# A change to a kernel

A Trainium2 kernel in raw Bass. Each change is traced through the code before it is run; then its result is given, and at the end why.

## The inputs

From the reference program:

~~~python
D_MODEL = 2048
BATCH = 1
SEQ = 256
DEPTH = 2
CHUNK = 64
QBLOCK = 128
N_MEM = 256
EPS = 1e-6
NEG = -1e30
FOX_HEADS = 8
FOX_HEAD_DIM = 128
FOX_WIDTH = FOX_HEADS * FOX_HEAD_DIM
MLA_HEADS = 8
MLA_NOPE = 128
MLA_ROPE = 64
MLA_V = 128
MLA_Q_RANK = 512
MLA_KV_RANK = 256
MLA_WIDTH = MLA_HEADS * MLA_V
ROPE_THETA = 10000.0
GLA_HEADS = 4
GLA_KEY_WIDTH = D_MODEL // 2
GLA_VAL_WIDTH = D_MODEL
GLA_DV = GLA_VAL_WIDTH // GLA_HEADS
GLA_GATE_RANK = 16
GLA_TAU = 16.0
MEM_HEADS = 4
MEM_HEAD_DIM = 128
MEM_WIDTH = MEM_HEADS * MEM_HEAD_DIM
EVEN_SIZES = (FOX_WIDTH, FOX_WIDTH, FOX_WIDTH, FOX_HEADS, FOX_WIDTH,
              MLA_Q_RANK, MLA_KV_RANK, MLA_ROPE, MLA_WIDTH,
              MEM_WIDTH, MEM_WIDTH)
ODD_SIZES = (GLA_KEY_WIDTH, GLA_KEY_WIDTH, GLA_VAL_WIDTH, GLA_GATE_RANK, GLA_VAL_WIDTH,
             MEM_WIDTH, MEM_WIDTH)
EVEN_IN = sum(EVEN_SIZES)
ODD_IN = sum(ODD_SIZES)
EVEN_MIX = FOX_WIDTH + MLA_WIDTH + MEM_WIDTH
N_EVEN = (DEPTH + 1) // 2
~~~

The reference program's inputs, by name, type and shape:

~~~text
x: float32 [1, 256, 2048]
mem: float32 [1, 256, 2048]
positions: int32 [1, 256]
e_norm_w: float32 [1, 2048]
e_w_in: float32 [1, 2048, 6984]
e_fox_b_f: float32 [1, 8]
e_mla_q_norm_w: float32 [1, 512]
e_mla_w_uq: float32 [1, 512, 1536]
e_mla_kv_norm_w: float32 [1, 256]
e_mla_w_ukv: float32 [1, 256, 2048]
e_mem_norm_w: float32 [1, 2048]
e_w_mem_kv: float32 [1, 2048, 1024]
e_w_out: float32 [1, 2560, 2048]
o_norm_w: float32 [1, 2048]
o_w_in: float32 [1, 2048, 7184]
o_gla_w_a2: float32 [1, 16, 1024]
o_gla_b_a: float32 [1, 1024]
o_gla_norm_w: float32 [1, 512]
o_mem_norm_w: float32 [1, 2048]
o_w_mem_kv: float32 [1, 2048, 1024]
o_w_out: float32 [1, 2560, 2048]
final_norm_w: float32 [2048]
~~~

## The kernel

This version passes the check below. Parts that the changes do not touch are left out, as marked.

~~~python
from contextlib import ExitStack
import numpy as np
import concourse.bass as bass
from concourse import mybir
F32 = mybir.dt.float32
F32R = mybir.dt.float32r
BF16 = mybir.dt.bfloat16
I32 = mybir.dt.int32
ALU = mybir.AluOpType
ACT = mybir.ActivationFunctionType
AX = mybir.AxisListType
P = 128
D = 2048
SEQ = 256
TT = SEQ // P
EPS = 1e-6
NEG = -1e30
FOX_H, MLA_H, MEM_H, GLA_H = 8, 8, 4, 4
HD = 128
ROPE = 64
QRANK, KVRANK = 512, 256
MLA_Q, MLA_KV = HD + ROPE, 2 * HD
GLA_DK, GLA_DV = 256, 512
GRANK = 16
TAU = 16.0
CHUNK = 64
MEMW = MEM_H * HD
# ... lines 28 to 33 stand in the diff
E_FF = 3 * FOXW
E_FG = E_FF + FOX_H
E_CQ = E_FG + FOXW
E_CKV = E_CQ + QRANK
# ... lines 38 to 40 left out
O_GA = 2 * GLA_H * GLA_DK + GLA_H * GLA_DV
O_GG = O_GA + GRANK
O_MQ = O_GG + GLA_H * GLA_DV
# ... lines 44 to 54 stand in the diff
def plan_streams():
    full = [2 * c for c in range(8)]
# ... lines 57 to 74 stand in the diff
        Stream("uq", "e_mla_w_uq", [0, 2], [16, 18], pan(0, 3), 0, tr("cq", [0, 2])),
# ... lines 76 to 88 stand in the diff
        x.chunk0, x.panel0 = chunk, panel
        chunk += x.kc * x.n
        panel += x.n
    return s
STREAMS = plan_streams()
AT = {s.name: s for s in STREAMS}
CHUNKS = STREAMS[-1].chunk0 + STREAMS[-1].kc * STREAMS[-1].n
GATES = ("fg", "memg_e", "mg", "gg", "memg_o")
HEADS = ([("fox", h, 0) for h in range(FOX_H)] + [("mem", h, 0) for h in range(MEM_H)]
         + [("mla", h, 0) for h in range(MLA_H)] + [("mem", h, 1) for h in range(MEM_H)])
V_MEM0, V_MLA, V_MEM1 = FOX_H, FOX_H + MEM_H, FOX_H + MEM_H + MLA_H
NH = len(HEADS)
NORMS = ["mem", "x_e", "cq", "ckv", "x_o"] + [f"gla{i}" for i in range(GLA_H * TT)] + ["final"]
def plan_schedule():
    at = []
    def put(n, step, *arg):
        at.append((n, len(at), step, arg))
    def transposes(stage, js, first, per=2):
        for i, j in enumerate(js):
            put(first + i // per, "T", stage, j)
    def head(v, n, b=1, d=3, e=4):
        put(n, "A", v)
        put(n + b, "B", v)
# ... lines 112 to 118 stand in the diff
    put(c, "sq", "x_e")
    for j in range(16):
        put(c + j // 2, "S", "x_e", j)
# ... lines 122 to 136 stand in the diff
    transposes("mix_e", range(16, 20), c + 5)
    put(c + 3, "kr")
# ... lines 139 to 144 left out
    for i in range(4):
        last = c + 4 * i + 3
        put(last + (i < 3), "sq", "x_o", i)
        if i < 3:
# ... lines 149 to 171 stand in the diff
def plan_banks():
    tp, sc = {}, {}
    def tp_use(*key):
        tp[key] = len(tp)
# ... lines 176 to 183 stand in the diff
                tp_use("Ar", *arg)
        elif step == "B":
# ... lines 186 to 188 left out
        elif step in ("G0", "G1"):
# ... lines 190 to 194 left out
TP, SC = plan_banks()
# ... lines 196 to 200 left out
PANEL_OF = {s.chunk0 + s.kc * (i + 1) - 1: (s, i) for s in STREAMS for i in range(s.n)}
def lin(a, coef, q):
# ... lines 203 to 213 stand in the diff
        top = (nc.sbuf_base + 63) // 64 * 64
        def region(nbytes):
            nonlocal top
            at = top
            top += (nbytes + 63) // 64 * 64
            return at
        def place(name, shape, dt=F32, at=None):
            if at is None:
                at = region(int(np.prod(shape[1:])) * (2 if dt == BF16 else 4))
            return nc.alloc_sbuf_tensor_at(name, shape, dt, offset=at)
        xres = place("xres", [P, TT, D])
# ... lines 225 to 250 left out
        proj_at = region(32 * KB)
        proj = place("proj", [P, TT, 4096], F32, proj_at)
        mem_t = place("mem_t", [P, D // P, SEQ], F32, proj_at)
        mem_rows = place("mem_rows", [P, TT, D], F32, proj_at + 16 * KB)
        x_t = place("x_t", [P, D // P, SEQ], F32, proj_at + 16 * KB)
        mk = [place(f"mk{i}", [P, TT, MEMW], F32, region_1 + (16 + 20 * i) * KB) for i in range(2)]
        gain_row = place("gain_row", [P, D], F32, proj_at)
# ... lines 258 to 260 left out
        mv = [place(f"mv{i}", [P, TT, MEMW], F32, mv_at[i]) for i in range(2)]
# ... lines 262 to 268 stand in the diff
        c_pos = place("c_pos", [P, SEQ], F32R, c_at)
        c_neg = place("c_neg", [P, SEQ], F32R, c_at + KB)
        q_rot_t = [place(f"q_rot_t{i}", [P, SEQ], F32, c_at + KB * i) for i in range(2)]
# ... lines 272 to 287 stand in the diff
        pos_f = place("pos_f", [P, TT])
        ssq = place("ssq", [P, len(NORMS), TT, 4])
        rms = place("rms", [P, len(NORMS), TT])
        rms_half = place("rms_half", [P, len(NORMS), TT])
        ntmp = place("ntmp", [P, TT, 4])
# ... lines 293 to 300 stand in the diff
        fz, fa, fs, fp = (place(f"fox_{n}", [FOX_H, SEQ], F32, s0 + 12 * KB + KB * i) for i, n in enumerate("zasp"))
        t_ang, t_n = (place(f"trig_{n}", [P, TT, ROPE // 2], F32, s0 + 18 * KB + KB * i)
# ... lines 303 to 312 stand in the diff
        acc = [bank[0:2], bank[2:4]]
# ... lines 314 to 317 left out
        def sem(name):
# ... lines 319 to 325 stand in the diff
        hi_ready, lo_ready = sem("hi_ready"), sem("lo_ready")
        chunk_used = sem("chunk_used")
        acc_free = [sem(f"acc_free{i}") for i in range(2)]
        tanh_ready = sem("tanh_ready")
        tp_ready = sem("tp_ready")
        tp_free = [sem(f"tp_free{i}") for i in range(2)]
        t_hi_ready = sem("t_hi_ready")
# ... lines 333 to 335 left out
        consts_ready, masks_ready, sel_ready = sem("consts_ready"), sem("masks_ready"), sem("sel_ready")
        sq_ready, rms_ready = sem("sq_ready"), sem("rms_ready")
        angle_ready, trig_ready = sem("angle_ready"), sem("trig_ready")
        rope_k_ready, rope_q_ready = sem("rope_k_ready"), sem("rope_q_ready")
        fox_abs_ready, fox_exp_ready, c_ready = sem("fox_abs_ready"), sem("fox_exp_ready"), sem("c_ready")
        gla_log_ready, gla_cum_ready, gla_exp_ready = (
            sem("gla_log_ready"), sem("gla_cum_ready"), sem("gla_exp_ready"))
        gla_end_ready, gla_decay_ready = sem("gla_end_ready"), sem("gla_decay_ready")
# ... lines 344 to 350 stand in the diff
            def link(ins):
                count[0] += 1
                ins.then_inc(s, 1)
                eng.wait_ge(s, count[0])
# ... lines 355 to 357 left out
        def wait_evac(eng, name, i=None):
            s = AT[name]
            m = s.panel0 + (s.n - 1 if i is None else i)
            eng.wait_ge(acc_free[m % 2], 2 * (m // 2) + 2)
# ... lines 362 to 396 left out
        def values(v, k):
            kind, h, layer = HEADS[v]
# ... lines 399 to 406 left out
            return {"fox": MIX_FOX, "mla": MIX_MLA, "mem": MIX_MEM}[kind] + h * HD
# ... lines 408 to 419 stand in the diff
            if s.name in ("mem_e", "mem_o"):
                layer = int(s.name == "mem_o")
                if i == 1:
# ... lines 423 to 433 stand in the diff
        def run_streams(eng, chunk, side_work, lag):
            def side(s, i, c, q):
                back = c - lag
                if q is None:
                    side_work(s.chunk0 + i * s.kc + back, None)
# ... lines 439 to 445 stand in the diff
                            side(s, i, c, q)
                        chunk(s, i, c, q)
                        if not lag:
# ... lines 449 to 458 stand in the diff
                        i += 1
            for n in range(CHUNKS - lag, CHUNKS + 1):
                side_work(n, None)
        def chunk_no(s, i, c, q):
# ... lines 463 to 490 stand in the diff
                        sp.dma_start(mem_rows[:, t, :],
                                     t_in["mem"][0, t * P:(t + 1) * P, :]).then_inc(mem_rows_in, 16)
                if n == 13:
                    sp.wait_ge(sq_ready, 1)
                    sp.dma_start(x_t[:, :, :], t_in["x_t"].rearrange("(k p) m -> p k m", p=P)).then_inc(x_t_in, 16)
# ... lines 496 to 502 stand in the diff
                    sp.wait_ge(gla_out_ready, GLA_H * TT)
# ... lines 504 to 513 stand in the diff
            g = nc.gpsimd
# ... lines 515 to 557 left out
            norm(3, 1, KVRANK)
# ... lines 559 to 565 stand in the diff
                                  proj[:, t, kc:kc + H2], proj[:, t, kc + H2:kc + ROPE],
# ... lines 567 to 586 left out
            for i in range(GLA_H * TT):
# ... lines 588 to 590 left out
                g.tensor_tensor(rms[:, k + i, 0:1], ntmp[:, 0, 2:3], rms[:, 4, i % TT:i % TT + 1],
                                ALU.mult).then_inc(rms_ready, 1)
            norm(len(NORMS) - 1, 4, D)
        @block.scalar
# ... lines 595 to 609 stand in the diff
                if n >= RING:
                    act.wait_ge(chunk_used, chunk_no(s, i, c, q) - RING + 1)
                a.activation(slot(hi, s, i, c), slot(raw, s, i, c), ACT.Copy).then_inc(hi_ready, 1)
# ... lines 613 to 661 left out
            def step_t(stage, j):
                u = TP["T", stage, j]
                act.wait_ge(tp_ready, u + 1)
                if stage == "mix_o" and j == 0:
                    act.wait_ge(sel_ready, 1)
                a.activation(act_hi[region_of(stage)][:, slot_of(stage, j), :], tp("T", stage, j)[:, 0:SEQ],
# ... lines 668 to 681 stand in the diff
                kind, h, _ = HEADS[v]
                scale = float((HD + ROPE) ** -0.5 if kind == "mla" else HD ** -0.5)
                if v >= 2:
                    act.wait_ge(score_ready, v - 1)
                act.wait_ge(tp_ready, TP["A", v] + 1)
# ... lines 687 to 693 left out
                if ("Ar", v) in TP:
# ... lines 695 to 697 left out
                    a.activation(q_rot_t[h // 2 % 2][:, :], tp("Ar", v)[:, 0:SEQ], ACT.Copy,
                                 scale=scale).then_inc(tp_free[TP["Ar", v] % 2], 1)
            def step_b(v):
# ... lines 701 to 704 left out
                elif v >= d:
                    act.wait_ge(tp_ready, TP["D", v - d] + 1)
                for t, c, n in spans(v):
# ... lines 708 to 716 stand in the diff
                if h:
# ... lines 718 to 732 left out
            def step_ge(h):
                u = TP["Ge", h]
                act.wait_ge(tp_ready, u + 1)
                a.activation(g_ke[:, :], tp("Ge", h)[:, 0:GLA_DK], ACT.Copy).then_inc(tp_free[u % 2], 1)
            def step_go(h, t):
                i = TT * h + t
                act.wait_ge(gla_out_ready, i + 1)
# ... lines 740 to 746 stand in the diff
                    move_out(*PANEL_OF[n], q)
# ... lines 748 to 751 left out
            for step, arg in BEFORE:
# ... lines 753 to 784 stand in the diff
                if n >= RING:
                    dve.wait_ge(chunk_used, chunk_no(s, i, c, q) - RING + 1)
                d.tensor_tensor(slot(lo, s, i, c), slot(raw, s, i, c), slot(hi, s, i, c).bitcast(F32),
                                ALU.subtract).then_inc(lo_ready, 1)
# ... lines 789 to 807 left out
                d.scalar_tensor_tensor(act_lo[r][:, at, :], tp("T", stage, j)[:, 0:SEQ], gain_of(stage, j),
                                       act_hi[r][:, at, :].bitcast(F32), ALU.mult,
                                       ALU.subtract).then_inc(tp_free[TP["T", stage, j] % 2], 1)
# ... lines 811 to 816 left out
            def step_mk(layer, i):
                u = TP["mk", layer, i]
                dve.wait_ge(tp_ready, u + 1)
                d.tensor_copy(mkt[layer][:, 2 * i:2 * i + 2, :].rearrange("p h m -> p (h m)"),
                              tp("mk", layer, i)[:, :]).then_inc(tp_free[u % 2], 1)
            def step_kr():
                u = TP["kr",]
# ... lines 824 to 830 stand in the diff
                                ALU.add).then_inc(tp_free[u % 2], 1)
# ... lines 832 to 837 stand in the diff
                link(d.tensor_tensor(fs[:, :], fs[:, :], fa[:, :], ALU.mult))
                link(d.tensor_tensor(fa[:, :], fs[:, :], fs[:, :], ALU.mult))
                link(d.tensor_scalar(fp[:, :], fa[:, :], 1.0 / 17, None, ALU.mult))
# ... lines 841 to 846 stand in the diff
                link(d.tensor_tensor_scan(fp[:, :], fa[:, :], fz[:, :], 0.0, ALU.mult, ALU.add))
                dve.wait_ge(masks_ready, 1)
                link(d.tensor_copy(c_pos[:, :], c_zero[:, :]))
                link(d.tensor_copy(c_pos[0:FOX_H, :], fp[:, :]))
                link(d.tensor_tensor(c_pos[32:32 + FOX_H, :], fp[:, :], c_pos[0:FOX_H, :].bitcast(F32),
                                     ALU.subtract))
                link(d.tensor_scalar(c_neg[:, :], c_pos[:, :].bitcast(F32), -1.0, None, ALU.mult))
                d.tensor_copy(ident_b[:, :], ident[:, :])
                d.tensor_copy(sel[:, :], sel_f[:, :]).then_inc(c_ready, 1)
            def step_b(v):
                dve.wait_ge(score_ready, v + 1)
                for t, c, n in spans(v):
                    last = d.tensor_reduce(neg_max[:, v, t:t + 1], sc("B", v)[:, c:c + n], AX.X, ALU.max,
                                           negate=True)
# ... lines 861 to 866 left out
                d.tensor_copy(pt_of(v)[:, 0:n], tp("D", v)[:, 0:n]).then_inc(tp_free[u % 2], 1)
# ... lines 868 to 878 left out
                    last = d.scalar_tensor_tensor(g, sc("B", v)[:, t * P:(t + 1) * P], rinv[:, v, t:t + 1], g,
                                                  ALU.mult, ALU.mult)
# ... lines 881 to 884 left out
                d.tensor_copy(ga_t[:, :], tp("gaT")[0:GRANK, 0:SEQ]).then_inc(tp_free[u % 2], 1)
# ... lines 886 to 905 left out
                d.scalar_tensor_tensor(g_qd[:, :], tp("Gq", h)[:, :], float(GLA_DK ** -0.5), g_ep[:, :],
                                       ALU.mult, ALU.mult).then_inc(tp_free[u % 2], 1)
# ... lines 908 to 918 left out
                link(d.tensor_tensor(g_a[:, :], tp("Gk", h)[:, :], g_a[:, :], ALU.mult))
# ... lines 920 to 925 left out
                d.tensor_tensor(g_en[:, :], tp("Gk", h)[:, :], g_en[:, :], ALU.mult).then_inc(tp_free[u % 2], 1)
# ... lines 927 to 933 left out
                d.tensor_copy(g_att[0:CHUNK, :, CHUNK:P], b[0:CHUNK, :, CHUNK:P]).then_inc(sc_free[SC["Ga", h] % 2], 1)
# ... lines 935 to 939 left out
            def step_go(h, t):
                i = TT * h + t
                k = NORMS.index("gla0") + i
                dve.wait_ge(rms_ready, k + 1)
                g = gate[1][:, t, h * GLA_DV:(h + 1) * GLA_DV]
                d.scalar_tensor_tensor(g, sc("Go", h, t)[:, :], rms[:, k, 0:1], g, ALU.mult,
                                       ALU.mult).then_inc(sc_free[SC["Go", h, t] % 2], 1)
# ... lines 947 to 954 stand in the diff
                    move_out(*PANEL_OF[n], q)
# ... lines 956 to 959 left out
            for step, arg in BEFORE:
                if step in steps:
                    steps[step](*arg)
# ... lines 963 to 972 stand in the diff
            pe.wait_ge(consts_ready, 1)
            def tr(dst, src):
                return nc.tensor.transpose(dst, src, ident[:, :])
# ... lines 976 to 985 left out
            def project(s, i, c, q):
                w = s.cols[i][1]
                m = s.panel0 + i
                if c == 0 and m >= 2:
                    pe.wait_ge(acc_free[m % 2], lin(2 * (m // 2), 2, q))
                if i == 0 and s.ready and q is None:
                    for key in s.ready(c):
                        if key in S_INDEX:
                            pe.wait_ge(staged_lo, S_INDEX[key] + 1)
# ... lines 995 to 1003 stand in the diff
                        xl = act_lo[s.act][:, k, t * P:(t + 1) * P]
# ... lines 1005 to 1009 left out
            def step_t(stage, j):
# ... lines 1011 to 1030 left out
            def step_mk(layer, i):
                b = take_tp("mk", layer, i)
                wait_evac(pe, "mem_o" if layer else "mem_e", 0)
                for h in range(2):
                    for t in range(TT):
# ... lines 1036 to 1046 stand in the diff
                pe.wait_ge(rope_k_ready, 1)
                for z in range(2):
# ... lines 1049 to 1052 left out
            def step_a(v):
                kind, h, layer = HEADS[v]
# ... lines 1055 to 1109 left out
            def step_e(v):
                wait_tp_free(pe, "D", v)
# ... lines 1112 to 1114 left out
                              start=(k == 0), stop=(i + 1 == len(bl) or bl[i + 1][0] != t))
# ... lines 1116 to 1124 stand in the diff
                wait_tp_free(pe, "gaT")
                pe.wait_ge(wa2_in, 16)
                for kk in range(2):
                    c = h * GLA_DK + kk * P
                    last = mm(b[:, kk * SEQ:(kk + 1) * SEQ], wa2[:, c:c + P], ga_t[:, :], start=True, stop=True)
# ... lines 1130 to 1137 stand in the diff
                        last = tr(b[:, kk * SEQ + t * P:kk * SEQ + (t + 1) * P], proj[:, t, c:c + P])
# ... lines 1139 to 1145 left out
            def step_ga(h):
# ... lines 1147 to 1156 left out
                last.then_inc(gla_att_ready, 1)
# ... lines 1158 to 1163 stand in the diff
                wait_tp_free(pe, "Ge", h)
# ... lines 1165 to 1168 left out
            def step_g1(h):
# ... lines 1170 to 1173 left out
                for kk in range(2):
                    wait_tp_free(pe, "Gs", h, kk)
# ... lines 1176 to 1182 stand in the diff
                     "G0": step_g0, "G1": step_g1}
# ... lines 1184 to 1192 left out
WEIGHTS = ["x", "mem", "e_w_in", "e_fox_b_f", "e_mla_w_uq", "e_mla_w_ukv", "e_w_mem_kv", "e_w_out",
           "o_w_in", "o_gla_w_a2", "o_w_mem_kv", "o_w_out", "final_norm_w"]
def kernel(**inputs):
    import concourse.bacc as bacc
    from concourse.bass_utils import run_bass_kernel_spmd
    arrays = {name: np.ascontiguousarray(inputs[name]) for name in WEIGHTS}
    def columns(name):
        return np.asarray(inputs[name])[0].reshape(-1, P).T
    arrays["gains"] = np.ascontiguousarray(np.concatenate([columns(n) for n in (
        "e_norm_w", "o_norm_w", "e_mem_norm_w", "o_mem_norm_w", "e_mla_q_norm_w", "e_mla_kv_norm_w",
        "o_gla_norm_w", "o_gla_b_a")], axis=1))
# ... lines 1204 to 1213 stand in the diff
    t_in = {name: nc.dram_tensor(f"in_{name}", a.shape, mybir.dt.from_np(a.dtype), kind="ExternalInput").ap()
# ... lines 1215 to 1219 left out
~~~

## The check

Each version is built for the chip and then run in the instruction-level simulator with its race detector on. The run must end, and the outputs must be finite and agree with the reference within bounds. A version can fail by a data race, a semaphore race, a deadlock, NaN or inf, wrong values, a read of memory that it has not written, or a refusal by the build. The simulator fills memory that was never written with NaN and refuses most reads of bytes that still belong to an earlier tile.

## Change 1, to the kernel above

~~~diff
--- before.py
+++ after.py
@@ -28,6 +28,9 @@
 FOXW = FOX_H * HD
 MIX = 2560
 MIX_KT = MIX // P
+CKVW = KVRANK + ROPE + FOX_H
+MQGA = MEMW + GRANK
+MEM_T_CUT = (0, 2, 4, 8, 12, 16)
 RING = 4
 LAG = 4
 PW = 512
@@ -44,11 +47,13 @@
 O_MEMG = O_MQ + MEMW
 G_E, G_O, G_EM, G_OM, G_CQ, G_CKV, G_GLA, G_BA = 0, 16, 32, 48, 64, 68, 70, 74
 G_COLS = 82
+KR_AT = 3 * FOXW + QRANK + KVRANK
+FF_AT = KR_AT + ROPE
+KR_SCRATCH = FF_AT + FOX_H
 MIX_FOX, MIX_MLA, MIX_MEM = 0, FOXW, 2 * FOXW
 class Stream:
-    def __init__(self, name, w, ktiles, slots, cols, act, ready=None, per=2):
+    def __init__(self, name, w, ktiles, slots, cols, act, ready=None):
         self.name, self.w, self.ktiles, self.slots, self.cols = name, w, ktiles, slots, cols
-        self.per = per
         self.act, self.ready = act, ready
         self.kc = len(ktiles)
         self.n = len(cols)
@@ -57,18 +62,16 @@
     pan = lambda c0, n: [(c0 + PW * i, PW) for i in range(n)]
     def tr(stage, js):
         return lambda c: [(stage, js[c]), (stage, js[c] + 1)]
-    def all_of(stage):
-        return lambda c: [(stage, j) for j in range(16)]
     out1 = [0, 2, 4, 6, 16, 18]
     out2 = [8, 10, 12, 14]
+    first_o = [16, 18, 0, 2, 4, 6, 8, 10]
     s = [
         Stream("mem_e", "e_w_mem_kv", full, full, pan(0, 2), 0, tr("mem_e", full)),
         Stream("mem_o", "o_w_mem_kv", full, full, pan(0, 2), 1, tr("mem_o", full)),
         Stream("fox", "e_w_in", full, full, pan(0, 6), 0, tr("x_e", full)),
-        Stream("ff", "e_ff_w", [0], [0], [(0, FOX_H)], 0, per=16),
         Stream("fg", "e_w_in", full, full, pan(E_FG, 2), 0),
         Stream("cq", "e_w_in", full, full, pan(E_CQ, 1), 0),
-        Stream("ckv", "e_w_in", full, full, [(E_CKV, KVRANK + ROPE)], 0),
+        Stream("ckv", "e_ckv_ff", full, full, [(0, CKVW)], 0),
         Stream("mq_e", "e_w_in", full, full, pan(E_MQ, 1), 0),
         Stream("memg_e", "e_w_in", full, full, pan(E_MEMG, 1), 0),
         Stream("mg", "e_w_in", full, full, pan(E_MG, 2), 0),
@@ -76,13 +79,12 @@
         Stream("ukv", "e_mla_w_ukv", [0], [12], pan(0, 4), 0, tr("ckv", [0])),
         Stream("out1_e", "e_w_out", out1, out1, pan(0, 4), 0, tr("mix_e", out1)),
         Stream("out2_e", "e_w_out", out2, out2, pan(0, 4), 0, tr("mix_e", out2)),
-        Stream("ga", "o_ga_w", [0], [0], [(0, GRANK)], 1, all_of("x_o"), per=16),
+        Stream("mq_o", "o_mq_ga", full, full, [(0, MQGA // 2), (MQGA // 2, MQGA // 2)], 1, tr("x_o", full)),
+        Stream("memg_o", "o_w_in", full, full, pan(O_MEMG, 1), 1),
         Stream("gqkv", "o_w_in", full, full, pan(0, 8), 1),
         Stream("gg", "o_w_in", full, full, pan(O_GG, 4), 1),
-        Stream("mq_o", "o_w_in", full, full, pan(O_MQ, 1), 1),
-        Stream("memg_o", "o_w_in", full, full, pan(O_MEMG, 1), 1),
-        Stream("out1_o", "o_w_out", full, full, pan(0, 4), 1, tr("mix_o", full)),
-        Stream("out2_o", "o_w_out", [16, 18], [16, 18], pan(0, 4), 1, tr("mix_o", [16, 18])),
+        Stream("out1_o", "o_w_out", first_o, first_o, pan(0, 4), 1, tr("mix_o", first_o)),
+        Stream("out2_o", "o_w_out", [12, 14], [12, 14], pan(0, 4), 1, tr("mix_o", [12, 14])),
     ]
     chunk = panel = 0
     for x in s:
@@ -112,7 +114,7 @@
         put(n + d, "D", v)
         put(n + e, "E", v)
     for j in range(16):
-        put(j // 2 - LAG - 1, "S", "mem_e", j)
+        put(j // 2 - LAG - (j < 2), "S", "mem_e", j)
         put(4 + j // 2, "S", "mem_o", j)
     put(3, "sq", "mem")
     c = AT["mem_o"].chunk0
@@ -122,15 +124,17 @@
     for i in range(2):
         put(c + 3 + i, "mk", 0, i)
         put(c + 12 + i, "mk", 1, i)
-    c = AT["fg"].chunk0
-    put(c + 5, "ffT")
+    put(AT["fg"].chunk0 + 2, "trig")
     c = AT["ckv"].chunk0
     put(c + 1, "sq", "cq")
     transposes("cq", range(4), c + 2)
     c = AT["mq_e"].chunk0
     put(c + 1, "sq", "ckv")
-    for v in range(FOX_H + MEM_H):
-        head(v, c - 1 + (5 * v + 1) // 2)
+    for i in range(3):
+        put(c + (0, 1, 2)[i], "ff", i)
+    head(0, c + 1, b=2)
+    for v in range(1, FOX_H + MEM_H):
+        head(v, c + 1 + (5 * v + 1) // 2)
     c = AT["uq"].chunk0
     transposes("ckv", range(2), c, 1)
     transposes("mix_e", range(8), c + 1)
@@ -149,23 +153,23 @@
             transposes("x_o", range(4 * i, 4 * i + 4), last + 1)
     for j in range(12, 16):
         put(last, "T", "x_o", j)
-    c = AT["gqkv"].chunk0
+    c = AT["memg_o"].chunk0
     put(c + 1, "gaT")
+    for i in range(MEM_H):
+        head(V_MEM1 + i, c + 5 + 3 * i)
     c = AT["gg"].chunk0
+    transposes("mix_o", range(16, 20), c - 2)
     for h in range(GLA_H):
-        n = c + 11 * h
+        n = c + 8 * h
         put(n, "Gz", h)
         for i, step in enumerate(("Gq", "Gk", "Ge", "Ga", "G0", "G1")):
             put(n + 4 + i, step, h)
     c = AT["out1_o"].chunk0
-    for j in range(4):
-        put(c - 1, "T", "mix_o", j)
-    transposes("mix_o", range(4, 16), c)
-    for i in range(MEM_H):
-        head(V_MEM1 + i, c + 1 + 4 * i)
-    transposes("mix_o", range(16, 20), AT["out2_o"].chunk0 - 4)
+    transposes("mix_o", range(12), c - 1)
+    transposes("mix_o", range(12, 16), c + 6)
     for i in range(4):
-        put(AT["out2_o"].chunk0 + 2 * i + 2, "sq", "final", i)
+        put(AT["out2_o"].chunk0 + 2 * i + 1, "y", i)
+        put(AT["out2_o"].chunk0 + 2 * i + 1, "sq", "final", i)
     at.sort()
     return [(n, step, arg) for n, _, step, arg in at]
 SCHEDULE = plan_schedule()
@@ -176,8 +180,10 @@
     def sc_use(*key):
         sc[key] = len(sc)
     for _, step, arg in SCHEDULE:
-        if step in ("T", "mk", "ffT", "kr", "gaT", "Gz", "Gq", "Gk", "Ge", "D"):
+        if step in ("T", "mk", "kr", "gaT", "Gz", "Gq", "Gk", "Ge", "D"):
             tp_use(step, *arg)
+        elif step == "ff" and arg[0] == 0:
+            tp_use("ffT")
         elif step == "A":
             tp_use(step, *arg)
             if HEADS[arg[0]][0] == "mla" and HEADS[arg[0]][1] % 2 == 0:
@@ -203,11 +209,14 @@
     return a if q is None else q * coef + a
 def looped(s):
     if s.n < 6 or s.kc % 2:
-        return 0
-    pairs = (s.n - 1) // 2
-    first = s.chunk0 + s.kc
+        return 0, 0
+    begin = 1 if s.n == 6 else 2
+    pairs = (s.n - 2) // 2
+    if begin == 2:
+        pairs -= 1
+    first = s.chunk0 + begin * s.kc
     assert not [n for n in AFTER if first - LAG <= n < first + pairs * 2 * s.kc], s.name
-    return pairs
+    return begin, pairs
 def build(nc, t_in, out):
     with ExitStack() as ctx:
         KB = 1024
@@ -262,7 +271,7 @@
         wa2 = place("wa2", [GRANK, GLA_H * GLA_DK], F32, mk_at[0])
         p1 = place("p1", [P, 2 * SEQ], F32, mv_at[0])
         pt1 = place("pt1", [P, 2 * SEQ], F32, mv_at[0] + 2 * KB)
-        mq = place("mq", [P, TT, MEMW])
+        mq = place("mq", [P, TT, MQGA])
         th_at = region(4 * KB)
         th = [place(f"tanh{i}", [P, PW], F32, th_at + 2 * KB * i) for i in range(TT)]
         c_at = region(2 * KB)
@@ -272,16 +281,17 @@
         qk1 = [place(f"qk1_{i}", [P, SEQ], F32, c_at + KB * i) for i in range(2)]
         junk = place("junk", [P, PW], BF16)
         ident = place("ident", [P, P])
-        ident_b = place("ident_b", [P, P], BF16)
-        fox_mask = place("fox_mask", [P, P], BF16)
-        mla_mask = place("mla_mask", [P, P], BF16)
+        layer_0_at = region(KB)
+        ident_b = place("ident_b", [P, P], BF16, layer_0_at)
+        fox_mask = place("fox_mask", [P, P], BF16, layer_0_at + KB // 4)
+        mla_mask = place("mla_mask", [P, P], BF16, layer_0_at + KB // 2)
+        cos = place("cos", [P, TT, ROPE // 2], F32, layer_0_at + 3 * KB // 4)
         gla_mask = place("gla_mask", [P, CHUNK])
         gains = place("gains", [P, G_COLS])
         half_gla = place("half_gla", [P, GLA_DV // P])
         sel_f = place("sel_f", [P, FOX_H])
         sel = place("sel", [P, FOX_H], F32R)
         fbias = place("fbias", [FOX_H, 1])
-        cos = place("cos", [P, TT, ROPE // 2])
         sin = place("sin", [P, TT, ROPE // 2])
         freq = place("freq", [P, ROPE // 2])
         pos_i = place("pos_i", [P, TT], I32)
@@ -293,8 +303,6 @@
         mhalf = place("mhalf", [P, TT])
         half_pi = place("half_pi", [P, 1])
         ones = place("ones", [P, 1])
-        ff = place("ff", [P, TT, FOX_H])
-        ga = place("ga", [P, TT, GRANK])
         neg_max = place("neg_max", [P, NH, TT])
         rsum = place("rsum", [P, NH, TT])
         rinv = place("rinv", [P, NH, TT])
@@ -303,10 +311,10 @@
                       for i, n in enumerate("an"))
         rope_a, rope_b = (place(f"rope_{n}", [P, MLA_H, ROPE // 2], F32, proj_at + 14 * KB + KB * i)
                           for i, n in enumerate("ab"))
-        kr_a, kr_b = (place(f"kr_{n}", [P, ROPE // 2], F32, proj_at + (4096 + 3904 + 64 * i) * 4)
+        kr_a, kr_b = (place(f"kr_{n}", [P, ROPE // 2], F32, proj_at + (4096 + KR_SCRATCH + 64 * i) * 4)
                       for i, n in enumerate("ab"))
         c_zero = place("c_zero", [P, SEQ], BF16, c_at + KB)
-        ga_t = place("ga_t", [GRANK, SEQ], F32, c_at)
+        ga_t = place("ga_t", [GRANK, SEQ], F32, layer_0_at)
         reset = place("reset", [P, 2 * SEQ], BF16, s1 + 19 * KB)
         assert top <= nc.sbuf_usable_end, (top, nc.sbuf_usable_end)
         bank = [ctx.enter_context(nc.psum_tensor(f"bank{i}", [P, PW], F32)) for i in range(8)]
@@ -319,7 +327,7 @@
             return ctx.enter_context(nc.semaphore(name))
         mem_rows_in, x_in, small_in, wa2_in, row_in, out_done = map(
             sem, ("mem_rows_in", "x_in", "small_in", "wa2_in", "row_in", "out_done"))
-        mem_t_in = [sem(f"mem_t_in{i}") for i in range(4)]
+        mem_t_in = [sem(f"mem_t_in{i}") for i in range(len(MEM_T_CUT) - 1)]
         x_t_in = sem("x_t_in")
         staged_hi, staged_lo = sem("staged_hi"), sem("staged_lo")
         raw_in = [sem(f"raw_in{i}") for i in range(RING)]
@@ -344,7 +352,8 @@
         gla_q_ready, gla_ops_ready, gla_att_ready = (
             sem("gla_q_ready"), sem("gla_ops_ready"), sem("gla_att_ready"))
         gla_out_ready = sem("gla_out_ready")
-        final_ready = sem("final_ready")
+        y_ready, left_ready, right_ready = sem("y_ready"), sem("left_ready"), sem("right_ready")
+        gains_in = sem("gains_in")
         act_step, dve_step, pool_step = sem("act_step"), sem("dve_step"), sem("pool_step")
         def linker(eng, s):
             count = [0]
@@ -408,12 +417,12 @@
         gate_panels = [(s, i) for s in STREAMS if s.name in GATES for i in range(s.n)]
         gate_index = {(s.name, i): k for k, (s, i) in enumerate(gate_panels)}
         def gate_dst(s, i):
-            layer = 0 if s.chunk0 < AT["ga"].chunk0 else 1
+            layer = 0 if s.chunk0 < AT["mq_o"].chunk0 else 1
             c = {"fg": MIX_FOX, "mg": MIX_MLA, "memg_e": MIX_MEM, "gg": 0, "memg_o": MIX_MEM}[s.name] + i * PW
             return gate[layer][:, :, c:c + PW]
         def norm_of(s):
             return NORMS.index({"e_w_mem_kv": "mem", "o_w_mem_kv": "mem", "e_w_in": "x_e", "o_w_in": "x_o",
-                                "e_ff_w": "x_e", "o_ga_w": "x_o",
+                                "e_ckv_ff": "x_e", "o_mq_ga": "x_o",
                                 "e_mla_w_uq": "cq", "e_mla_w_ukv": "ckv"}[s.w])
         def copy_dst(s, i, t, q):
             w = s.cols[0][1]
@@ -423,11 +432,7 @@
                     return mv[layer][:, t, :]
                 return mk[layer][:, t, :]
             if s.name in ("mq_e", "mq_o"):
-                return mq[:, t, :]
-            if s.name == "ff":
-                return ff[:, t, :]
-            if s.name == "ga":
-                return ga[:, t, :]
+                return mq[:, t, i * w:(i + 1) * w]
             base = {"fox": 0, "gqkv": 0, "uq": 0, "ukv": MLA_H * MLA_Q, "cq": 3 * FOXW,
                     "ckv": 3 * FOXW + QRANK}[s.name]
             return proj[:, t, bass.ds(lin(base + i * PW, 2 * PW, q), w)]
@@ -439,7 +444,7 @@
                 elif back in (-1, s.kc - 1):
                     side_work(s.chunk0 + i * s.kc + back, q)
             for s in STREAMS:
-                pairs = looped(s)
+                begin, pairs = looped(s)
                 def panel(i, q):
                     for c in range(s.kc):
                         if lag:
@@ -449,10 +454,10 @@
                             side(s, i, c, q)
                 i = 0
                 while i < s.n:
-                    if i == 1 and pairs:
+                    if i == begin and pairs:
                         with eng.Fori(0, pairs) as q:
-                            panel(1, q)
-                            panel(2, q)
+                            panel(begin, q)
+                            panel(begin + 1, q)
                         i += 2 * pairs
                     else:
                         panel(i, None)
@@ -463,28 +468,26 @@
             return lin(s.chunk0 + i * s.kc + c, 2 * s.kc, q)
         def slot(ring, s, i, c):
             n, w = s.chunk0 + i * s.kc + c, s.cols[i][1]
-            return ring[:, n % RING, 0:s.per * w].rearrange("p (k n) -> p k n", k=s.per)
+            return ring[:, n % RING, 0:2 * w].rearrange("p (k n) -> p k n", k=2)
         block = ctx.enter_context(nc.Block())
         @block.sync
         def _(sp):
             def load_mem_t(i):
-                sp.dma_start(mem_t[:, 4 * i:4 * i + 4, :],
-                             t_in["mem_t"][4 * P * i:4 * P * (i + 1), :].rearrange("(k p) m -> p k m", p=P)
+                k0, k1 = MEM_T_CUT[i], MEM_T_CUT[i + 1]
+                sp.dma_start(mem_t[:, k0:k1, :],
+                             t_in["mem_t"][P * k0:P * k1, :].rearrange("(k p) m -> p k m", p=P)
                              ).then_inc(mem_t_in[i], 16)
             def load(s, i, c, q):
                 n = s.chunk0 + i * s.kc + c
                 if n >= RING:
                     sp.wait_ge(lo_ready, chunk_no(s, i, c, q) - RING + 1)
                 c0, w = s.cols[i]
-                if s.per == 2:
-                    kt = s.ktiles[c]
-                    src = t_in[s.w][0, kt * P:(kt + 2) * P, bass.ds(lin(c0, 2 * PW, q), w)]
-                    src = src.rearrange("(k p) n -> p k n", p=P)
-                else:
-                    src = t_in[s.w]
+                kt = s.ktiles[c]
+                src = t_in[s.w][0, kt * P:(kt + 2) * P, bass.ds(lin(c0, 2 * PW, q), w)]
+                src = src.rearrange("(k p) n -> p k n", p=P)
                 sp.dma_start(slot(raw, s, i, c), src).then_inc(raw_in[n % RING], 16)
             def side_work(n, q):
-                if 0 <= n < 3:
+                if 0 <= n < len(MEM_T_CUT) - 2:
                     load_mem_t(n + 1)
                 if n == 4:
                     for t in range(TT):
@@ -496,7 +499,7 @@
                 if n == 17:
                     for t in range(TT):
                         sp.dma_start(xres[:, t, :], t_in["x"][0, t * P:(t + 1) * P, :]).then_inc(x_in, 16)
-                if n == AT["ga"].chunk0 - 4:
+                if n == AT["mq_o"].chunk0:
                     sp.wait_ge(score_ready, V_MLA)
                     sp.dma_start(wa2[:, :], t_in["o_gla_w_a2"][0]).then_inc(wa2_in, 16)
                 if n == AT["out2_o"].chunk0 - 8:
@@ -504,10 +507,13 @@
                     sp.dma_start(gain_row[:, :], t_in["final_norm_w"].partition_broadcast(P)).then_inc(row_in, 16)
             load_mem_t(0)
             run_streams(sp, load, side_work, 0)
+            half = D // 2
             for t in range(TT):
-                sp.wait_ge(final_ready, t + 1)
-                sp.dma_start(out[0, t * P:(t + 1) * P, :], y[:, t, :]).then_inc(out_done, 16)
-            sp.wait_ge(out_done, 16 * TT)
+                for i, ready in enumerate((left_ready, right_ready)):
+                    sp.wait_ge(ready, t + 1)
+                    sp.dma_start(out[0, t * P:(t + 1) * P, i * half:(i + 1) * half],
+                                 y[:, t, i * half:(i + 1) * half]).then_inc(out_done, 16)
+            sp.wait_ge(out_done, 16 * 2 * TT)
         @block.gpsimd
         def _(pool):
             link = linker(pool, pool_step)
@@ -559,7 +565,7 @@
             pool.wait_ge(trig_ready, 1)
             link(g.memset(k_rot[:, :, :, :, :], 0.0))
             wait_evac(pool, "ckv")
-            kc = 3 * FOXW + QRANK + KVRANK
+            kc = KR_AT
             for t in range(TT):
                 for z in range(2):
                     last = rotate(k_rot[:, t, z, z, 0:H2], k_rot[:, t, z, z, H2:ROPE],
@@ -595,15 +601,16 @@
         def _(act):
             link = linker(act, act_step)
             a = nc.scalar
-            a.dma_start(gains[:, :], t_in["gains"]).then_inc(small_in, 16)
+            a.dma_start(gains[:, :], t_in["gains"]).then_inc(gains_in, 16)
             a.dma_start(pos_i[:, :], t_in["pos"]).then_inc(small_in, 16)
             a.dma_start(freq[:, :], t_in["freq"]).then_inc(small_in, 16)
             a.dma_start(fbias[:, :], t_in["e_fox_b_f"].rearrange("a h -> h a")).then_inc(small_in, 16)
-            act.wait_ge(angle_ready, 1)
-            act.wait_ge(consts_ready, 1)
-            a.activation(sin[:, :, :], t_ang[:, :, :], ACT.Sin)
-            a.activation(cos[:, :, :], t_n[:, :, :], ACT.Sin, bias=half_pi[:, 0:1],
-                         scale=-1.0).then_inc(trig_ready, 1)
+            def step_trig():
+                act.wait_ge(angle_ready, 1)
+                act.wait_ge(consts_ready, 1)
+                a.activation(sin[:, :, :], t_ang[:, :, :], ACT.Sin)
+                a.activation(cos[:, :, :], t_n[:, :, :], ACT.Sin, bias=half_pi[:, 0:1],
+                             scale=-1.0).then_inc(trig_ready, 1)
             def split_hi(s, i, c, q):
                 n = s.chunk0 + i * s.kc + c
                 act.wait_ge(raw_in[n % RING], lin(16 * (n // RING + 1), 16 * 2 * s.kc // RING, q))
@@ -668,14 +675,15 @@
                              ACT.Copy, scale=gain_of(stage, j)).then_inc(t_hi_ready, 1)
             def step_s(stage, j):
                 if S_INDEX[stage, j] == 0:
-                    act.wait_ge(small_in, 16 * 4)
+                    act.wait_ge(gains_in, 16)
                 src = mem_t
                 if stage == "x_e":
                     act.wait_ge(chunk_used, AT["mem_o"].chunk0)
                     act.wait_ge(x_t_in, 16)
                     src = x_t
                 else:
-                    act.wait_ge(mem_t_in[j // 4], 16)
+                    piece = max(i for i, k in enumerate(MEM_T_CUT) if k <= j)
+                    act.wait_ge(mem_t_in[piece], 16)
                 a.activation(act_hi[int(stage == "mem_o")][:, j, :], src[:, j, :], ACT.Copy,
                              scale=gain_of(stage, j)).then_inc(staged_hi, 1)
             def step_a(v):
@@ -708,9 +716,10 @@
                     last = a.activation(p_of(v)[:, c:c + n], sc("B", v)[:, c:c + n], ACT.Exp,
                                         bias=neg_max[:, v, t:t + 1], accum_out=rsum[:, v, t:t + 1])
                 last.then_inc(exp_ready, 1)
-            def step_ff():
-                act.wait_ge(fox_abs_ready, 1)
-                a.activation(fs[:, :], fa[:, :], ACT.Exp, scale=-1.0).then_inc(fox_exp_ready, 1)
+            def step_ff(part):
+                if part == 0:
+                    act.wait_ge(fox_abs_ready, 1)
+                    a.activation(fs[:, :], fa[:, :], ACT.Exp, scale=-1.0).then_inc(fox_exp_ready, 1)
             def step_gz(h):
                 u = TP["Gz", h]
                 act.wait_ge(tp_ready, u + 1)
@@ -740,7 +749,7 @@
                 act.wait_ge(sq_ready, NORMS.index("gla0") + i)
                 a.activation(junk[:, :], sc("Go", h, t)[:, :], ACT.Square,
                              accum_out=ssq[:, NORMS.index("gla0") + i, 0, 0:1]).then_inc(sq_ready, 1)
-            steps = {"T": step_t, "S": step_s, "A": step_a, "B": step_b, "ffT": step_ff, "Gz": step_gz,
+            steps = {"T": step_t, "S": step_s, "A": step_a, "B": step_b, "ff": step_ff, "trig": step_trig, "Gz": step_gz,
                      "Ge": step_ge, "sq": squares, "G0": lambda h: step_go(h, 0), "G1": lambda h: step_go(h, 1)}
             def side_work(n, q):
                 if n in PANEL_OF:
@@ -753,32 +762,40 @@
                 if step in steps:
                     steps[step](*arg)
             run_streams(act, split_hi, side_work, LAG)
+            k = len(NORMS) - 1
+            act.wait_ge(rms_ready, k + 1)
+            act.wait_ge(y_ready, D // PW)
+            for t in range(TT):
+                a.activation(y[:, t, D // 2:D], y[:, t, D // 2:D], ACT.Copy,
+                             scale=rms[:, k, t:t + 1]).then_inc(right_ready, 1)
         @block.vector
         def _(dve):
             link = linker(dve, dve_step)
             d = nc.vector
-            dve.wait_ge(small_in, 16 * 4)
-            link(d.tensor_copy(pos_f[:, :], pos_i[:, :]))
-            for t in range(TT):
-                last = d.tensor_scalar(t_ang[:, t, :], freq[:, :], pos_f[:, t:t + 1], None, ALU.mult)
-            link(last)
-            link(d.tensor_scalar(t_n[:, :, :], t_ang[:, :, :], float(1 / (2 * np.pi)), None, ALU.mult))
-            magic = float(1.5 * 2 ** 23)
-            link(d.tensor_scalar(t_n[:, :, :], t_n[:, :, :], magic, magic, ALU.add, ALU.subtract))
-            rest, parts = 2 * np.pi, []
-            for i in range(5):
-                grid = 2.0 ** (-3 - 6 * i)
-                part = np.floor(rest / grid) * grid if i < 4 else rest
-                parts.append(float(part))
-                rest -= part
-            for part in parts:
-                link(d.scalar_tensor_tensor(t_ang[:, :, :], t_n[:, :, :], -part, t_ang[:, :, :],
-                                            ALU.mult, ALU.add))
-            top_angle = 3.1415925
-            link(d.tensor_scalar(t_ang[:, :, :], t_ang[:, :, :], top_angle, -top_angle, ALU.min, ALU.max))
-            d.scalar_tensor_tensor(t_n[:, :, :], t_ang[:, :, :], -1.0, t_ang[:, :, :], ALU.mult,
-                                   ALU.max).then_inc(angle_ready, 1)
-            d.tensor_scalar(half_gla[:, :], gains[:, G_GLA:G_GLA + 4], 0.5, None, ALU.mult).then_inc(sel_ready, 1)
+            def step_trig():
+                dve.wait_ge(small_in, 16 * 3)
+                dve.wait_ge(gains_in, 16)
+                link(d.tensor_copy(pos_f[:, :], pos_i[:, :]))
+                for t in range(TT):
+                    last = d.tensor_scalar(t_ang[:, t, :], freq[:, :], pos_f[:, t:t + 1], None, ALU.mult)
+                link(last)
+                link(d.tensor_scalar(t_n[:, :, :], t_ang[:, :, :], float(1 / (2 * np.pi)), None, ALU.mult))
+                magic = float(1.5 * 2 ** 23)
+                link(d.tensor_scalar(t_n[:, :, :], t_n[:, :, :], magic, magic, ALU.add, ALU.subtract))
+                rest, parts = 2 * np.pi, []
+                for i in range(5):
+                    grid = 2.0 ** (-3 - 6 * i)
+                    part = np.floor(rest / grid) * grid if i < 4 else rest
+                    parts.append(float(part))
+                    rest -= part
+                for part in parts:
+                    link(d.scalar_tensor_tensor(t_ang[:, :, :], t_n[:, :, :], -part, t_ang[:, :, :],
+                                                ALU.mult, ALU.add))
+                top_angle = 3.1415925
+                link(d.tensor_scalar(t_ang[:, :, :], t_ang[:, :, :], top_angle, -top_angle, ALU.min, ALU.max))
+                d.scalar_tensor_tensor(t_n[:, :, :], t_ang[:, :, :], -1.0, t_ang[:, :, :], ALU.mult,
+                                       ALU.max).then_inc(angle_ready, 1)
+                d.tensor_scalar(half_gla[:, :], gains[:, G_GLA:G_GLA + 4], 0.5, None, ALU.mult).then_inc(sel_ready, 1)
             def split_lo(s, i, c, q):
                 n = s.chunk0 + i * s.kc + c
                 dve.wait_ge(hi_ready, chunk_no(s, i, c, q) + 1)
@@ -824,7 +841,7 @@
                 dve.wait_ge(tp_ready, u + 1)
                 d.tensor_copy(k_rot_t[:, :, :].rearrange("p z m -> p (z m)"),
                               tp("kr")[:, :]).then_inc(tp_free[u % 2], 1)
-            def step_ff():
+            def ff_abs():
                 u = TP["ffT",]
                 dve.wait_ge(tp_ready, u + 1)
                 d.tensor_scalar(fz[:, :], tp("ffT")[0:FOX_H, 0:SEQ], fbias[:, 0:1], None,
@@ -832,6 +849,7 @@
                 dve.wait_ge(tp_free[u % 2], u // 2 + 1)
                 d.scalar_tensor_tensor(fa[:, :], fz[:, :], -1.0, fz[:, :], ALU.mult,
                                        ALU.max).then_inc(fox_abs_ready, 1)
+            def ff_series():
                 dve.wait_ge(fox_exp_ready, 1)
                 link(d.tensor_scalar(fa[:, :], fs[:, :], 2.0, None, ALU.add))
                 link(d.reciprocal(fa[:, :], fa[:, :]))
@@ -841,6 +859,7 @@
                 for odd in range(15, 1, -2):
                     link(d.scalar_tensor_tensor(fp[:, :], fp[:, :], 1.0 / odd, fa[:, :], ALU.add, ALU.mult))
                 link(d.scalar_tensor_tensor(fp[:, :], fp[:, :], 1.0, fs[:, :], ALU.add, ALU.mult))
+            def ff_sum():
                 link(d.tensor_scalar(fz[:, :], fz[:, :], 0.0, None, ALU.min))
                 link(d.scalar_tensor_tensor(fz[:, :], fp[:, :], -2.0, fz[:, :], ALU.mult, ALU.add))
                 link(d.memset(fa[:, :], 1.0))
@@ -947,8 +966,15 @@
             def step_g0(h):
                 step_state(h)
                 step_go(h, 0)
-            steps = {"T": step_t, "S": step_s, "mk": step_mk, "kr": step_kr, "ffT": step_ff, "B": step_b, "D": step_d,
-                     "E": step_e, "gaT": step_ga_t, "Gz": step_gz, "Gq": step_gq, "Gk": step_gk, "Ga": step_ga,
+            def step_y(i):
+                cols = slice(i * PW, (i + 1) * PW)
+                wait_evac(dve, "out2_o", i)
+                dve.wait_ge(row_in, 16)
+                for t in range(TT):
+                    last = d.tensor_tensor(y[:, t, cols], xres[:, t, cols], gain_row[:, cols], ALU.mult)
+                last.then_inc(y_ready, 1)
+            steps = {"T": step_t, "S": step_s, "mk": step_mk, "kr": step_kr, "B": step_b, "D": step_d,
+                     "ff": lambda i: (ff_abs, ff_series, ff_sum)[i](), "trig": step_trig, "y": step_y, "E": step_e, "gaT": step_ga_t, "Gz": step_gz, "Gq": step_gq, "Gk": step_gk, "Ga": step_ga,
                      "G0": step_g0, "G1": lambda h: step_go(h, 1)}
             def side_work(n, q):
                 if n in PANEL_OF:
@@ -963,10 +989,10 @@
             run_streams(dve, split_lo, side_work, LAG)
             k = len(NORMS) - 1
             dve.wait_ge(rms_ready, k + 1)
-            dve.wait_ge(row_in, 16)
+            dve.wait_ge(y_ready, D // PW)
             for t in range(TT):
-                d.scalar_tensor_tensor(y[:, t, :], xres[:, t, :], rms[:, k, t:t + 1], gain_row[:, :], ALU.mult,
-                                       ALU.mult).then_inc(final_ready, 1)
+                d.tensor_scalar(y[:, t, 0:D // 2], y[:, t, 0:D // 2], rms[:, k, t:t + 1], None,
+                                ALU.mult).then_inc(left_ready, 1)
         @block.tensor
         def _(pe):
             mm = nc.tensor.matmul
@@ -995,9 +1021,9 @@
                         else:
                             wait_tp_free(pe, "T", *key)
                 pe.wait_ge(lo_ready, chunk_no(s, i, c, q) + 1)
-                for j in range(s.per):
+                for j in range(2):
                     k = s.slots[c] + j
-                    first, end = (c == 0 and j == 0), (c == s.kc - 1 and j == s.per - 1)
+                    first, end = (c == 0 and j == 0), (c == s.kc - 1 and j == 2 - 1)
                     wh, wl = slot(hi, s, i, c)[:, j, :], slot(lo, s, i, c)[:, j, :]
                     for t in range(TT):
                         xh = act_hi[s.act][:, k, t * P:(t + 1) * P]
@@ -1036,11 +1062,13 @@
                         c = (2 * i + h) * HD
                         last = tr(b[:, h * SEQ + t * P:h * SEQ + (t + 1) * P], mk[layer][:, t, c:c + HD])
                 last.then_inc(tp_ready, 1)
-            def step_ff():
+            def step_ff(part):
+                if part:
+                    return
                 b = take_tp("ffT")
-                wait_evac(pe, "ff")
+                wait_evac(pe, "ckv")
                 for t in range(TT):
-                    last = tr(b[0:FOX_H, t * P:(t + 1) * P], ff[:, t, :])
+                    last = tr(b[0:FOX_H, t * P:(t + 1) * P], proj[:, t, FF_AT:FF_AT + FOX_H])
                 last.then_inc(tp_ready, 1)
             def step_kr():
                 b = take_tp("kr")
@@ -1116,9 +1144,9 @@
                 last.then_inc(out_ready, 1)
             def step_ga_t():
                 b = take_tp("gaT")
-                wait_evac(pe, "ga")
+                wait_evac(pe, "mq_o")
                 for t in range(TT):
-                    last = tr(b[0:GRANK, t * P:(t + 1) * P], ga[:, t, :])
+                    last = tr(b[0:GRANK, t * P:(t + 1) * P], mq[:, t, MEMW:MQGA])
                 last.then_inc(tp_ready, 1)
             def step_gz(h):
                 b = take_tp("Gz", h)
@@ -1130,8 +1158,8 @@
                 last.then_inc(tp_ready, 1)
             def step_gqk(step, h, base):
                 b = take_tp(step, h)
-                wait_evac(pe, "gqkv")
-                wait_evac(pe, "gqkv", 6)
+                wait_evac(pe, "gqkv", 2)
+                wait_evac(pe, "gqkv", 3)
                 for kk in range(2):
                     for t in range(TT):
                         c = base + h * GLA_DK + kk * P
@@ -1158,6 +1186,8 @@
             def step_g0(h):
                 at = 2 * GLA_H * GLA_DK + h * GLA_DV
                 b = take_sc("Go", h, 0)
+                wait_evac(pe, "gqkv", 6)
+                wait_evac(pe, "gqkv", 7)
                 pe.wait_ge(sc_free[SC["Ga", h] % 2], SC["Ga", h] // 2 + 1)
                 mm(b[:, :], g_att[:, 0, :], proj[:, 0, at:at + GLA_DV], start=True,
                    stop=True).then_inc(gla_out_ready, 1)
@@ -1176,7 +1206,7 @@
                     last = mm(b[:, :], g_qs[:, kk * P:(kk + 1) * P], g_st[:, kk, :], start=False,
                               stop=(kk == 1))
                 last.then_inc(gla_out_ready, 1)
-            steps = {"T": step_t, "mk": step_mk, "ffT": step_ff, "kr": step_kr, "A": step_a, "B": step_b,
+            steps = {"T": step_t, "mk": step_mk, "ff": step_ff, "kr": step_kr, "A": step_a, "B": step_b,
                      "D": step_d, "E": step_e, "gaT": step_ga_t, "Gz": step_gz,
                      "Gq": lambda h: step_gqk("Gq", h, 0),
                      "Gk": lambda h: step_gqk("Gk", h, GLA_H * GLA_DK), "Ge": step_ge, "Ga": step_ga,
@@ -1204,10 +1234,10 @@
     arrays["pos"] = np.ascontiguousarray(np.asarray(inputs["positions"]).reshape(TT, P).T)
     arrays["x_t"] = np.ascontiguousarray(arrays["x"][0].T)
     arrays["mem_t"] = np.ascontiguousarray(arrays["mem"][0].T)
-    def narrow(w, c, n):
-        return np.ascontiguousarray(w[0][:, c:c + n].reshape(D // P, P, n).transpose(1, 0, 2))
-    arrays["e_ff_w"] = narrow(arrays["e_w_in"], E_FF, FOX_H)
-    arrays["o_ga_w"] = narrow(arrays["o_w_in"], O_GA, GRANK)
+    def packed(name, *cols):
+        return np.ascontiguousarray(np.concatenate([arrays[name][:, :, c:c + n] for c, n in cols], axis=2))
+    arrays["e_ckv_ff"] = packed("e_w_in", (E_CKV, KVRANK + ROPE), (E_FF, FOX_H))
+    arrays["o_mq_ga"] = packed("o_w_in", (O_MQ, MEMW), (O_GA, GRANK))
     f = np.float32(1.0) / (np.float32(10000.0) ** (np.arange(0, ROPE, 2, dtype=np.float32) / np.float32(ROPE)))
     arrays["freq"] = np.ascontiguousarray(np.broadcast_to(f.astype(np.float32), (P, ROPE // 2)))
     nc = bacc.Bacc("TRN2", target_bir_lowering=False, num_devices=1)
~~~

### Trace

1. Hunks in order.
- Constants: CKVW=328, MQGA=528, MEM_T_CUT, KR_AT=3840, FF_AT=3904, KR_SCRATCH=3912; `per` goes.
- Streams: `ff` joins `ckv`; `ga` joins `mq_o` (2 panels of 264); mq_o and memg_o precede gqkv; the out1_o/out2_o k-tiles are reordered.
- Schedule: `trig` at fg+2; `ff` in three parts; mem_o heads before GLA; GLA stride 11 to 8; `y` steps.
- `looped` returns (begin, pairs).
- SBUF: mq wider, `layer_0_at` holds ident_b, both masks and cos; ga_t lies over them; kr scratch moves.
- Semaphores: gains_in, five mem_t_in, y_ready, left_ready, right_ready.
- Engines: trig becomes a step; final scaling is split between ACT and DVE; gqkv waits change; host arrays are packed.

2. ckv columns. Base is 3072+512=3584, width 328, so it ends at 3912. Normed values end at 3840, rope at 3904, ff at 3912. `kr_a` starts at row 1 column 3912 and `kr_b` at 3976, ending at 4008, below 4096. No overlap. Byte offset 32032 is element aligned. Both new matmul widths, 328 and 264, fit one 512-word bank.

3. Does `rope_b` (`proj_at + 14 KB + KB`) destroy ff? It covers row 0 columns 3840 to 4095, including 3904. The ff transposes run on PE at mq_e+0; q rotation concerns uq output, which PE projects later. Matmuls complete in program order, so data from uq implies that the transposes are done. The pool wait for uq itself is in omitted lines.

4. small_in now gets three DMAs, 48 in total; DVE waits `16 * 3`, and gains_in for half_gla. ACT's first S step waits gains_in. fbias is read in ff_abs, after trig on the same DVE queue, so it is covered. sel_ready still rises once, at fg+2, far before mix_o j=0. No printed wait for 64 remains.

5. mem_t pieces: (0,2),(2,4),(4,8),(8,12),(12,16). Piece 0 is loaded first; `0 <= n < 4` loads 1 to 4. For j=3 `max(...)` gives 1, for j=15 it gives 4. S of pair 0 is at -5, pair 1 at -3, pair 2 at -2. ACT handles n=c-4 before split c, so pair c is staged before PE's chunk c needs it.

6. trig placement. t_ang lies at s0+18 KB, written at fg+2 now. mk panels reach DVE through tp_ready in earlier mk steps, so an old mk alias there would be consumed. ACT waits angle_ready at n=fg+2, and DVE issues it at the same n with equal lag. Neither needs a further ACT split first. Pool waits trig_ready before rotating.

7. ff deadlock question, with c=mq_e.chunk0. PE at n=c waits the ckv evacuation, done by ACT at n=c-1, before split c+3. Split c+2 requires chunk_used of c-1, already met. ACT waits fox_abs_ready from DVE part 0; DVE part 1 waits ACT's exp. If PE held at c+1 for c_ready, DVE's part 2 (n=c+2) comes after split c+5, needing chunk_used c+2; PE has finished chunk c+1, so the count is c+2. This moves. Head 0: A c+1, B c+3, D c+4, E c+5. The scratch layout of head 0 beside fz is omitted and cannot be checked.

8. looped. fox: begin 1, pairs 2, panels 1 to 4. gqkv: begin 2, pairs 3-1=2, panels 2 to 5; the guarded interval is gqkv+12 to +47. Mem heads start at memg_o+5+3i; the last E is at +18, gqkv+10, outside it. mix_o 16..19 are at gg-2, gqkv+62 and +63. Inside the loop, i=2 with back -1 moves panel 1 at q=0 and 3 at q=1; i=3 moves 2 and 4; panel 5 is moved at panel 6. All eight are moved once. Both the ring stride 16 and the accumulator parity hold.

9. mq_o. `i * w` gives 0:264 and 264:528; mq_e gives 0:512. gaT reads 512:528, in the panel that `wait_evac(pe, "mq_o")` names. A head reading panel 0 runs at memg_o+5, after PE's own acc_free wait for memg_o's c=0, two panels after mq_o's panel 0 and on the same parity. Covered for either evacuation split.

10. ga_t over ident_b, masks and cos: 1 KiB exactly. DVE writes it after tp_ready of gaT, which follows all layer 0 head matmuls on PE. cos readers on pool feed rope_k/rope_q_ready before the MLA heads' scores. qk1 at c_at no longer meets ga_t. wa2's load waits score_ready 12, the end of layer 0 memory scores.

11. GLA at stride 8. G0(h) at gg+8h+8; gate panel h is evacuated at gg+8h+7: 7/8, 15/16, 23/24, 31/32. Gz(1) ties with G0(0) at gg+8 but was inserted later, so G0 is first; G1(0) is at 9. Could ACT at Gz(1), under its omitted `if h:`, wait for G1(0)? Chunks through gg+11 are already split by ACT, and DVE's state copy precedes its Gz(1), so PE can still reach n=9. Gq(1), at 12, overwrites g_qd only after PE's tp_ready, past G1(0). q and k lie in panels 0 to 3 and PE waits 2 and 3; v waits 6 and 7 in G0. G1 follows on the same queue.

12. mix_o. Slots 16 and 18 are needed first and transposed at gg-2 and gg-1, after the E steps. j=0..11 run at out1-1 to out1+4; chunk out1+2 needs 0,1 and out1+7 needs 10,11. Head 3 ends at out1+1, and j=12..15 come at out1+6 and +7. x_o's last use is chunk out1-1, ahead of T on PE. out2_o uses 12..15. The k-tiles cover 0 to 19 once each.

13. y step i is at out2+2i+1, after DVE's own move_out at the same n; `wait_evac(dve, "out2_o", i)` covers DVE's own residual adds, `row_in` the gain. The row DMA waits gla_out_ready 8, met by out1+1, long before out1+24. Both scalings wait `y_ready` 4 and rms; they touch disjoint halves. Sync waits left and right per t; out_done totals 64. y's address is omitted. Squares at the move_out index already occurred for x_o i=3.

14. Space: mq grows 128 bytes, ff and ga free 192; the total shrinks. Array names match t_in and norm_of; shapes [1,2048,328] and [1,2048,528] suit `t_in[s.w][0, ...]`.

15. Weighing. The riskiest access is ga_t over layer 0 constants, closed by `dve` waiting on gaT's tp_ready behind PE order. What remains is unseen aliasing: mem_o heads against layer 1 scratch such as `reset`, head 0 against fz, and y. Printed lines show no fault, so the forecast is a pass with that reserve.

Verdict before the run: it passes the check (chance of passing: 71 in 100).

### Result

The version passed the check.

## Why change 1 passed

A near version read memory that it had not written, or went out of bounds:

~~~text
RuntimeError: Attempt to read data for sbuf tensor ga_t_140 (id: 97) accessed memory that's potentially conflicting with
  - qk1_0_101 (line 231, 
~~~

From that version to this one:

~~~diff
--- before.py
+++ after.py
@@ -158,13 +158,14 @@
     for i in range(MEM_H):
         head(V_MEM1 + i, c + 5 + 3 * i)
-    c = AT["gqkv"].chunk0
+    c = AT["gg"].chunk0
+    transposes("mix_o", range(16, 20), c - 2)
     for h in range(GLA_H):
-        n = c + 52 + 11 * h
+        n = c + 8 * h
         put(n, "Gz", h)
         for i, step in enumerate(("Gq", "Gk", "Ge", "Ga", "G0", "G1")):
             put(n + 4 + i, step, h)
-    transposes("mix_o", range(16, 20), AT["gg"].chunk0 + 8)
     c = AT["out1_o"].chunk0
-    transposes("mix_o", range(16), c - 1)
+    transposes("mix_o", range(12), c - 1)
+    transposes("mix_o", range(12, 16), c + 6)
     for i in range(4):
         put(AT["out2_o"].chunk0 + 2 * i + 1, "y", i)
@@ -281,7 +282,9 @@
         junk = place("junk", [P, PW], BF16)
         ident = place("ident", [P, P])
-        ident_b = place("ident_b", [P, P], BF16)
-        fox_mask = place("fox_mask", [P, P], BF16)
-        mla_mask = place("mla_mask", [P, P], BF16)
+        layer_0_at = region(KB)
+        ident_b = place("ident_b", [P, P], BF16, layer_0_at)
+        fox_mask = place("fox_mask", [P, P], BF16, layer_0_at + KB // 4)
+        mla_mask = place("mla_mask", [P, P], BF16, layer_0_at + KB // 2)
+        cos = place("cos", [P, TT, ROPE // 2], F32, layer_0_at + 3 * KB // 4)
         gla_mask = place("gla_mask", [P, CHUNK])
         gains = place("gains", [P, G_COLS])
@@ -290,5 +293,4 @@
         sel = place("sel", [P, FOX_H], F32R)
         fbias = place("fbias", [FOX_H, 1])
-        cos = place("cos", [P, TT, ROPE // 2])
         sin = place("sin", [P, TT, ROPE // 2])
         freq = place("freq", [P, ROPE // 2])
@@ -313,5 +315,5 @@
                       for i, n in enumerate("ab"))
         c_zero = place("c_zero", [P, SEQ], BF16, c_at + KB)
-        ga_t = place("ga_t", [GRANK, SEQ], F32, c_at)
+        ga_t = place("ga_t", [GRANK, SEQ], F32, layer_0_at)
         reset = place("reset", [P, 2 * SEQ], BF16, s1 + 19 * KB)
         assert top <= nc.sbuf_usable_end, (top, nc.sbuf_usable_end)
~~~

The tightest point is the lifetime of `ga_t`. `put(c + 1, "gaT")` writes it at memg_o+1, and the `Gz` steps, whose PE part multiplies `ga_t[:, :]`, run until gg+24. This change also puts the layer 1 memory heads in between: `head(V_MEM1 + i, c + 5 + 3 * i)` gives A steps at memg_o+5, +8, +11 and +14. The near version kept `ga_t` at `c_at`, where `qk1` index 0 also starts, and each takes 1 KiB. Its message names that pair: a read of `ga_t` meets bytes now held by `qk1_0`. The writing head step is left out, so a memory head as the writer is likely.

What differs here is `ga_t = place("ga_t", [GRANK, SEQ], F32, layer_0_at)`. The 1 KiB there held `ident_b`, the two masks and `cos`, three tiles of 256 bytes and a `cos` of 256 bytes, and the clean run shows no later reader of them. DVE writes `ga_t` only after `tp_ready` of gaT, which PE raises behind its layer 0 head work.

The kernel before the change also had `ga_t` at `c_at`. Order protected it: its memory heads started at out1_o+1 and its last `Gz` ran at gg+33, with out1_o further on. The rule comes from the stated check, which refuses most reads of bytes another tile has taken, and from the message.

The trace in hindsight. The forecast was right. Step 10 decided it: it placed `ga_t` exactly over the layer 0 constants and noted that `qk1` at `c_at` no longer meets it; step 15 ranked that access first. It did not spell out that the moved heads fall between gaT and the last `Gz`, though steps 8 and 11 give the positions. Step 3 rested on a left-out pool wait, step 6 on an assumed mk alias, step 7 on an unseen head 0 scratch layout, and step 13 on the unseen address of `y`. The pass settles these doubts for the simulator, along with the one about `reset`; the chip was not run.

To carry over. When a schedule change moves steps between the write and the last read of a tile that shares an address, list every tile at that address and check that none is written in the new interval. If the tile is moved instead, check that the former holders of its new bytes have had their last reader.
